# Transformer layer: forgetting attention, gated linear recurrence, output projection, feed-forward block

A Trainium2 kernel in Tile, and a series of changes to it. Each change is traced through the code, then its result is given.

The kernel takes four token tiles, the last with 32 extra sample tokens, through norm, input projections, FoX attention, an HGRN recurrence, the output projection and a feed-forward block. Weights and activations are split into high and low F32R parts, and `mm3` forms each of its products from three matmuls that accumulate in PSUM. The Python class `Flow` keeps a modelled clock: `dense` emits the projection strips and calls `pump` at their yields, and generators that are due (tails, `build`, `attention`) emit their instructions in between. That emission order fixes the order in which the tiles of a tag are first written, so it decides whether slots come free. The counts `fox_done`, `mix_done`, `att_done` and `out_done`, together with the `row_use` lock, decide when a generator may start.

## The inputs

The reference program's inputs, by name, type and shape:

~~~text
x_prompt: float32 [1, 2048, 1024]
x_sample: float32 [1, 32, 1024]
cache_fox_k: float32 [1, 1, 256, 8, 64]
cache_fox_v: float32 [1, 1, 256, 8, 64]
cache_fox_logf: float32 [1, 1, 256, 8]
state_hgrn: float32 [1, 1, 4, 128, 128]
norm1: float32 [1, 1024]
w_in: float32 [1, 1024, 3592]
b_fox_f: float32 [1, 8]
q_norm_gain: float32 [1, 64]
k_norm_gain: float32 [1, 64]
hgrn_lb_logits: float32 [2, 512]
hgrn_out_norm: float32 [1, 512]
w_out: float32 [1, 1024, 1024]
norm2: float32 [1, 1024]
w_up: float32 [1, 1024, 4096]
w_down: float32 [1, 4096, 1024]
~~~

## The kernel

This version passes the check below. Parts that the changes do not touch are left out, as marked.

~~~python
import heapq
from contextlib import ExitStack
import concourse.bass as bass
import concourse.tile as tile
from concourse import mybir
from concourse.masks import make_identity
from concourse._compat import with_exitstack
F32 = mybir.dt.float32
F32R = mybir.dt.float32r
U32 = mybir.dt.uint32
AF = mybir.ActivationFunctionType
ALU = mybir.AluOpType
AX = mybir.AxisListType
PSUM = bass.MemoryType.PSUM
DRAM = bass.MemoryType.DRAM
P = 128
D = 1024
KT = D // P
T = 2048
TS = 32
PAST = 256
NK = PAST + TS
HB = 8
DH = 64
HA = 4
CH = 64
FF = 4096
EPS = 1e-6
NEG = -1.0e30
QN = [512, 512, 512, 544]
QCH = [[(0, 512)], [(0, 512)], [(0, 512)], [(0, 272), (272, 272)]]
QT = [[(0, 128), (128, 128), (256, 128), (384, 128)]] * 3 + [
    [(0, 128), (128, 128), (256, 128), (384, 128), (512, 32)]
]
class Flow:
    def __init__(self):
        self.t = 0.0
        self.n = 0
        self.q = []
    def spawn(self, gen, lat=0.0):
        self.n += 1
        heapq.heappush(self.q, (self.t + lat, self.n, gen))
    def step(self):
        due, n, gen = heapq.heappop(self.q)
        self.t = max(self.t, due)
        lat = next(gen, None)
        if lat is not None:
            heapq.heappush(self.q, (self.t + lat, n, gen))
    def pump(self):
        while self.q and self.q[0][0] <= self.t:
            self.step()
    def until(self, cond):
        while not cond():
            self.step()
    def dense(self, *gens):
        for g in gens:
            for _ in g:
                self.pump()
# ... lines 59 to 66 left out
):
# ... lines 68 to 70 left out
    def mm(out, lhsT, rhs, start, stop):
        n = rhs.free_size()
        if rhs.dtype == F32:
            flow.t += max(n, 32) * 4 * 0.00042
        else:
            flow.t += n * 0.00042 if n >= 256 else 0.213
        pe.matmul(out, lhsT, rhs, start=start, stop=stop)
    def tp(out, in_, idn):
        flow.t += 0.109
        pe.transpose(out, in_, idn)
# ... lines 81 to 89 left out
    dram = ctx.enter_context(tc.tile_pool(name="dram", bufs=1, space=DRAM))
    const = ctx.enter_context(tc.tile_pool(name="const", bufs=1))
    acts = ctx.enter_context(tc.tile_pool(name="acts", bufs=2))
    wpool = ctx.enter_context(tc.tile_pool(name="wpool", bufs=2))
    rows = ctx.enter_context(tc.tile_pool(name="rows", bufs=2))
    small = ctx.enter_context(tc.tile_pool(name="small", bufs=4))
    att = ctx.enter_context(tc.tile_pool(name="att", bufs=2))
    ps_mm = ctx.enter_context(tc.tile_pool(name="ps_mm", bufs=2, space=PSUM))
    ps_tr = ctx.enter_context(tc.tile_pool(name="ps_tr", bufs=2, space=PSUM))
    ps_x = ctx.enter_context(tc.tile_pool(name="ps_x", bufs=3, space=PSUM))
    ps_o = ctx.enter_context(tc.tile_pool(name="ps_o", bufs=1, space=PSUM))
    KS = dram.tile([HB, P, T], F32, name="KS")
    QS = dram.tile([HB, P, T], F32, name="QS")
    VS = dram.tile([T, HB, P], F32, name="VS")
    NC = dram.tile([HB, 2, T], F32, name="NC")
    MIX = dram.tile([T + TS, D], F32, name="MIX")
    X2 = dram.tile([T + TS, D], F32, name="X2")
    KSS = dram.tile([TS, HB * DH], F32, name="KSS")
    QSS = dram.tile([TS, HB * DH], F32, name="QSS")
    VSS = dram.tile([TS, HB * DH], F32, name="VSS")
    NCS = dram.tile([HB, NK], F32, name="NCS")
    act.preload_act_table_set("natural_log_exp_and_others")
    ident = const.tile([P, P], F32, name="ident")
    make_identity(nc, ident)
    identr = const.tile([P, P], F32R, name="identr")
    dve.tensor_copy(identr, ident)
    init = ExitStack()
    ipool = init.enter_context(tc.tile_pool(name="init", bufs=1))
    zero = ipool.tile([P, 512], F32, name="zero")
    dve.memset(zero, 0.0)
    wq = const.tile([P, 512], F32, name="wq")
    pool.affine_select(out=wq, in_=zero, compare_op=ALU.is_ge, fill=NEG, base=384,
                       pattern=[[-1, 512]], channel_multiplier=1)
    wk = const.tile([P, P], F32, name="wk")
    pool.affine_select(out=wk, in_=zero[:, 0:P], compare_op=ALU.is_ge, fill=NEG, base=0,
                       pattern=[[1, P]], channel_multiplier=-1)
    ones = const.tile([P, P], F32, name="ones")
    dve.memset(ones, 1.0)
    tri = const.tile([P, P], F32, name="tri")
    pool.affine_select(out=tri, in_=ones, compare_op=ALU.is_ge, fill=0.0, base=0,
                       pattern=[[1, P]], channel_multiplier=-1)
    phalf = const.tile([P, 8], F32, name="phalf")
    pool.memset(phalf, -0.5)
    sel = const.tile([P, 65], F32R, name="sel")
    dve.tensor_copy(sel, zero[:, 0:65])
    dve.tensor_copy(sel[:, 64:65], ones[:, 0:1])
    kg = const.tile([P, DH], F32, name="kg")
    sp.dma_start(kg, k_gain[0].partition_broadcast(P))
    qg = const.tile([P, DH], F32, name="qg")
    sp.dma_start(qg, q_gain[0].partition_broadcast(P))
    dve.tensor_scalar(qg, qg, float(DH) ** -0.5, None, op0=ALU.mult)
    bfox = const.tile([P, HB], F32, name="bfox")
    sp.dma_start(bfox, b_fox_f[0].partition_broadcast(P))
    og = const.tile([P, HA], F32, name="og")
    sp.dma_start(og, out_norm[0].rearrange("(h p) -> p h", p=P))
    lbl = const.tile([P, 2, HA], F32, name="lbl")
    sp.dma_start(lbl, lb_logits.rearrange("r (h p) -> p r h", p=P))
    lmx = const.tile([P, HA], F32, name="lmx")
    dve.tensor_tensor(lmx, lbl[:, 0, :], lbl[:, 1, :], op=ALU.max)
    lex = const.tile([P, 2, HA], F32, name="lex")
    for r in range(2):
# ... lines 151 to 154 left out
    lb = const.tile([P, HA], F32, name="lb")
    dve.tensor_tensor(lb, lex[:, 0, :], lmx, op=ALU.mult)
    oml = const.tile([P, HA], F32, name="oml")
    dve.tensor_scalar(oml, lb, -1.0, 1.0, op0=ALU.mult, op1=ALU.add)
    kBs = []
    for i in range(4):
        t = const.tile([98, 512], F32R, name=f"kB{i}")
        dve.tensor_copy(t[64:98, :], zero[64:98, :])
        dve.tensor_copy(t[96:98, :].rearrange("p (a b) -> p a b", b=P),
                        ones[96:98, :].unsqueeze(1).to_broadcast([2, 4, P]))
        kBs.append(t)
    qCs = []
    for i in range(2):
        t = const.tile([98, 512], F32R, name=f"qC{i}")
        dve.tensor_copy(t[64:98, :], zero[64:98, :])
        dve.tensor_copy(t[64:66, :].rearrange("p (a b) -> p a b", b=P),
                        ones[64:66, :].unsqueeze(1).to_broadcast([2, 4, P]))
        qCs.append(t)
    mpads = []
    for i in range(2):
        t = const.tile([P, 4, 98], F32R, name=f"mpad{i}")
        dve.tensor_copy(t, zero[:, 0:392].rearrange("p (a b) -> p a b", b=98))
        mpads.append(t)
    init.close()
    def rstd(out, ss, n, cnt):
        pool.tensor_scalar(out, ss, 1.0 / cnt, EPS, op0=ALU.mult, op1=ALU.add)
        pool.tensor_tensor(out, out, phalf[0:out.shape[0], 0:n], op=ALU.pow)
    def load_w(src, kt, ncols, pfx):
        raw = wpool.tile([P, kt, ncols], F32, tag="wraw", name=f"wr{pfx}", bufs=2)
        sp.dma_start(raw, src.rearrange("(k p) c -> p k c", p=P))
        hi = wpool.tile([P, kt, ncols], F32R, tag="whi", name=f"wh{pfx}")
        act.copy(hi, raw)
        lo = wpool.tile([P, kt, ncols], F32R, tag="wlo", name=f"wl{pfx}")
        pool.tensor_tensor(lo, raw, hi.bitcast(F32), op=ALU.subtract)
        return hi, lo
    def mm3(out, wh, wl, ah, al, kts):
        n = len(kts)
        for i, (kw, ka) in enumerate(kts):
            if i:
                yield
            mm(out, wh(kw), ah(ka), start=(i == 0), stop=False)
            mm(out, wh(kw), al(ka), start=False, stop=False)
            mm(out, wl(kw), ah(ka), start=False, stop=(i == n - 1))
    uid = [0]
    def nid():
        uid[0] += 1
        return uid[0]
    def new_acts(q):
        n = QN[q]
        u = nid()
        hi = acts.tile([P, KT, n], F32R, tag="ahi", name=f"ahi{u}")
        lo = acts.tile([P, KT, n], F32R, tag="alo", name=f"alo{u}")
        return hi, lo
    def to_acts(row, w, hi, lo, t0):
        for g in range(2):
            tr = ps_tr.tile([P, 4, P], F32, tag="tr", name=f"ta{nid()}")
            for j in range(4):
                kt = 4 * g + j
                tp(tr[:, j, 0:w], row[0:w, kt * P:(kt + 1) * P], ident[0:w, 0:w])
            act.copy(hi[:, 4 * g:4 * g + 4, t0:t0 + w], tr[:, :, 0:w])
            dve.tensor_tensor(lo[:, 4 * g:4 * g + 4, t0:t0 + w], tr[:, :, 0:w],
                              hi.bitcast(F32)[:, 4 * g:4 * g + 4, t0:t0 + w], op=ALU.subtract)
            yield 1.2
    def tok_rows(pr, sm, q, t0, w):
        if t0 < 512:
            return pr[q * 512 + t0:q * 512 + t0 + w, :]
        return sm[0:w, :]
    def load_gain(src):
        gb = const.tile([P, D], F32, tag="gbc", name=f"gbc{nid()}")
        sp.dma_start(gb, src.partition_broadcast(P))
        return gb
    row_use = []
    def build(q, getrow, done, gb=None):
        while row_use:
            yield 0.5
        row_use.append(1)
        hi, lo = new_acts(q)
        def prep(t0, w):
            row = rows.tile([P, D], F32, tag="row", name=f"row{nid()}")
            sp.dma_start(row[0:w, :], getrow(q, t0, w))
            if gb is not None:
                ss = small.tile([P, 2], F32, tag="ss", name=f"ss{nid()}")
                for g in range(2):
                    junk = ps_tr.tile([P, 512], F32, tag="tr", name=f"junk{nid()}")
                    act.activation(junk[0:w, :], row[0:w, 512 * g:512 * g + 512], AF.Square,
                                   accum_out=ss[0:w, g:g + 1])
                r = small.tile([P, 1], F32, tag="rs", name=f"rs{nid()}")
                pool.tensor_tensor(r[0:w, :], ss[0:w, 0:1], ss[0:w, 1:2], op=ALU.add)
                rstd(r[0:w, :], r[0:w, :], 1, D)
                dve.scalar_tensor_tensor(out=row[0:w, :], in0=row[0:w, :], scalar=r[0:w, :],
                                         in1=gb[0:w, :], op0=ALU.mult, op1=ALU.mult)
            return row, w, t0
        lat = 4.0 if gb is None else 7.5
        ts = QT[q]
        cur = prep(*ts[0])
        for i in range(len(ts)):
            nxt = prep(*ts[i + 1]) if i + 1 < len(ts) else None
            yield lat if i == 0 else lat - 3.0
            row, w, t0 = cur
            yield from to_acts(row, w, hi, lo, t0)
            cur = nxt
        done[q] = (hi, lo)
        row_use.clear()
    tmp_stack = ExitStack()
    tmp = tmp_stack.enter_context(tc.tile_pool(name="tmp", bufs=12))
    def tt(shape, dt=F32, tag="t", bufs=None):
        return tmp.tile(shape, dt, tag=tag, name=f"{tag}{nid()}", bufs=bufs)
    smask = tmp.tile([P, 544], F32, tag="smask", name="smask", bufs=1)
    dve.memset(smask, 1.0)
    dve.memset(smask[:, 0:512].rearrange("p (c s) -> p c s", s=CH)[:, :, 0], 0.0)
    dve.memset(smask[:, 512:513], 0.0)
    ATs = []
    for i in range(2):
        t = tmp.tile([P, 4, P], F32, tag=f"AT{i}", name=f"AT{i}", bufs=1)
        dve.memset(t, 0.0)
        ATs.append(t)
    def strip(col, A, qs, evac):
        hi, lo = load_w(w_in[:, col:col + P], KT, P, nid())
        for q in qs:
            ah, al = A[q]
            for c0, n in QCH[q]:
                ps = ps_mm.tile([P, 512], F32, tag="mm", name=f"mm{nid()}")
                yield from mm3(ps[:, 0:n], lambda k: hi[:, k, :], lambda k: lo[:, k, :],
                               lambda k: ah[:, k, c0:c0 + n], lambda k: al[:, k, c0:c0 + n],
                               [(k, k) for k in range(KT)])
                g = evac(q, c0, n, ps)
# ... lines 281 to 283 left out
    cprev = [None]
    fox_done = [0, 0, 0, 0]
    def fox_gate(A, qs):
        wf = wpool.tile([P, KT, HB], F32, tag="wf", name=f"wf{nid()}", bufs=1)
        sp.dma_start(wf, w_in[:, 3584:3592].rearrange("(k p) c -> p k c", p=P))
        w2 = wpool.tile([P, KT, 40], F32R, tag="w2", name=f"w2{nid()}", bufs=1)
# ... lines 290 to 292 left out
        for q in qs:
            ah, al = A[q]
            z = tt([HB, 544])
            for c0, n in QCH[q]:
                ps = ps_mm.tile([P, 512], F32, tag="mm", name=f"mm{nid()}")
# ... lines 298 to 304 left out
    def gate_tail(q, z):
            nt = len(QT[q])
            tr = ps_tr.tile([P, 8, HB], F32, tag="tr", name=f"tg{nid()}")
            for i, (t0, w) in enumerate(QT[q]):
                tp(tr[0:w, i, :], z[:, t0:t0 + w], ident[0:HB, 0:HB])
            X = small.tile([P, 5, HB], F32, tag="lx", name=f"lx{nid()}", bufs=2)
            Y = small.tile([P, 5, HB], F32, tag="ly", name=f"ly{nid()}", bufs=2)
            U = small.tile([P, 5, HB], F32, tag="lu", name=f"lu{nid()}", bufs=2)
            E = small.tile([P, 5, HB], F32, tag="le", name=f"le{nid()}", bufs=2)
            parts = [(P, 0, 4)] + ([(TS, 4, 1)] if nt == 5 else [])
            for w, a, m in parts:
# ... lines 316 to 323 left out
                ez = small.tile([P, 5, HB], F32, tag="lz", name=f"lz{nid()}", bufs=2)[s]
# ... lines 325 to 334 left out
            lt = ps_tr.tile([HB, 512], F32, tag="tr", name=f"tl{nid()}")
# ... lines 336 to 343 left out
            cprev[0] = small.tile([HB, 1], F32, tag="cl", name=f"cl{nid()}", bufs=2)
# ... lines 345 to 352 left out
            if nt == 5:
                sp.dma_start(nls, X[0:TS, 4, :])
                cg = small.tile([P, 2, HB], F32, tag="cg", name="cg", bufs=1)
                sp.dma_start(cg, cache_logf[0, 0].rearrange("(t p) h -> p t h", p=P))
                st = ps_tr.tile([HB, 512], F32, tag="tr", name=f"tl{nid()}")
# ... lines 358 to 367 left out
                sp.dma_start(NCS, ns[:, 0:NK])
            fox_done[q] += 1
    def fox_kq(A, qs, s, which):
        base = 2048 if which == "q" else 2560
        gain = qg if which == "q" else kg
        bufs = {}
        def evac(q, c0, n, ps):
            if c0 == 0:
                bufs[q] = tt([P, 544])
            act.copy(bufs[q][:, c0:c0 + n], ps[:, 0:n])
            if c0 + n == QN[q]:
                return finish(q, bufs[q])
        def norm(q, tr, w, m):
# ... lines 381 to 383 left out
            ss = small.tile([P, 8], F32, tag="kss", name=f"kss{nid()}")[0:w, 0:g]
            dve.tensor_reduce(out=ss, in_=sq.rearrange("p (g d) -> p g d", d=DH), axis=AX.X, op=ALU.add)
            r = small.tile([P, 8], F32, tag="krs", name=f"krs{nid()}")[0:w, 0:g]
# ... lines 387 to 394 left out
        def finish(q, z):
            tr = ps_tr.tile([P, 512], F32, tag="tr", name=f"tk{nid()}")
# ... lines 397 to 403 left out
            tb = ps_tr.tile([P, 512], F32, tag="tr", name=f"tk{nid()}")
# ... lines 405 to 410 left out
            S = QS if which == "q" else KS
            first, second = (hi, lo) if which == "q" else (lo, hi)
            for e in range(2):
# ... lines 414 to 416 left out
                sp.dma_start(S[h, 64:128, cols], second.bitcast(F32)[64 * e:64 * e + 64, 0:512])
            fox_done[q] += 1
            if QN[q] > 512:
                yield 1.0
                tr = ps_tr.tile([P, 512], F32, tag="tr", name=f"tk{nid()}")
# ... lines 422 to 426 left out
                else:
                    sp.dma_start(QSS[:, s * P:(s + 1) * P], kn)
                fox_done[q] += 1
        yield from strip(base + s * P, A, qs, evac)
    def fox_v(A, qs, s):
        bufs = {}
        def evac(q, c0, n, ps):
            if c0 == 0:
                bufs[q] = tt([P, 544])
            act.copy(bufs[q][:, c0:c0 + n], ps[:, 0:n])
            if c0 + n == QN[q]:
                return finish(q, bufs[q])
        def finish(q, z):
            tr = ps_tr.tile([P, 512], F32, tag="tr", name=f"tv{nid()}")
# ... lines 441 to 447 left out
            for e in range(2):
# ... lines 449 to 452 left out
                sp.dma_start(VS[q * 512:(q + 1) * 512, 2 * s + e, :].rearrange("(t p) c -> p t c", p=P),
                             hl.bitcast(F32)[:, 0:512].rearrange("p (t c) -> p t c", c=P))
            fox_done[q] += 1
            yield 0.5
            if QN[q] > 512:
                tr = ps_tr.tile([P, 512], F32, tag="tr", name=f"tv{nid()}")
# ... lines 459 to 462 left out
                sp.dma_start(VSS[:, s * P:(s + 1) * P], v[0:TS, 0:P])
                fox_done[q] += 1
        yield from strip(3072 + s * P, A, qs, evac)
    FOX_N = [13, 13, 13, 25]
    def fox(A, qs):
        yield from fox_gate(A, qs)
        for s in range(4):
            yield from fox_kq(A, qs, s, "k")
            yield from fox_v(A, qs, s)
            yield from fox_kq(A, qs, s, "q")
    S_cur = [None] * HA
    h_done = [0] * HA
    mix_done = [0] * 4
    att_done = [0] * 4
    hg_done = [0] * 4
    at_busy = [False, False]
    MIX_N = [HA + HB, HA + HB, HA + HB, HA + HB + 1]
    def c3(a):
        return a.rearrange("p (c s) -> p c s", s=CH)
    def hgrn(A, qs, h):
        st = {q: {} for q in qs}
        if S_cur[h] is None:
            S_cur[h] = tmp.tile([P, P], F32, tag=f"S{h}", name=f"S{h}i", bufs=2)
            dve.memset(S_cur[h], 0.0)
        def evac_f(q, c0, n, ps):
            d = st[q]
# ... lines 489 to 504 left out
            cols = small.tile([P, 3, 9], F32, tag="hc", name=f"hc{nid()}", bufs=4)
# ... lines 506 to 519 left out
            ec = small.tile([P, 3, 9], F32, tag="he", name=f"he{nid()}", bufs=4)
# ... lines 521 to 527 left out
        def evac_q(q, c0, n, ps):
# ... lines 529 to 536 left out
            EL = ec[:, 2, 0:8].rearrange("p (i two) -> p i two", two=2)
            cc = small.tile([P, 4, 8], F32, tag="hcc", name=f"hcc{nid()}", bufs=4)
            fq = cc[:, 0, :].rearrange("p (i two) -> p i two", two=2)
            fk = cc[:, 1, :].rearrange("p (i two) -> p i two", two=2)
            xq = cc[:, 2, 0:4]
            dec = cc[:, 3, 0:4]
            dve.tensor_copy(fq[:, :, 0], E1[:, :, 0])
            dve.tensor_tensor(fq[:, :, 1], E1[:, :, 1], EL[:, :, 0], op=ALU.mult)
            dve.tensor_tensor(fk[:, :, 0], E2[:, :, 0], EL[:, :, 1], op=ALU.mult)
            dve.tensor_copy(fk[:, :, 1], E2[:, :, 1])
            dve.tensor_tensor(xq, E1[:, :, 1], E2[:, :, 0], op=ALU.mult)
            dve.tensor_tensor(dec, EL[:, :, 0], EL[:, :, 1], op=ALU.mult)
            QE = tt([P, 544])
            dve.tensor_tensor(c3(QE[:, 0:512]), c3(qr[:, 0:512]),
                              cc[:, 0, :].unsqueeze(2).to_broadcast([P, 8, CH]), op=ALU.mult)
            QX = tt([P, 4, CH], tag="qx", bufs=2)
# ... lines 553 to 555 left out
            dve.tensor_tensor(c3(K2[:, 0:512]), c3(kr[:, 0:512]),
                              cc[:, 1, :].unsqueeze(2).to_broadcast([P, 8, CH]), op=ALU.mult)
            return q_tail(q, d, qr, kr, QE, QX, K2, ec, dec)
        def q_tail(q, d, qr, kr, QE, QX, K2, ec, dec):
            n = QN[q]
            yield 2.5
            while at_busy[q % 2]:
                yield 0.5
            at_busy[q % 2] = True
            ap = ps_x.tile([P, 4, P], F32, tag="x", name=f"xa{nid()}")
# ... lines 566 to 574 left out
            kp = ps_tr.tile([P, 4, P], F32, tag="tr", name=f"th{nid()}")
# ... lines 576 to 579 left out
            if n > 512:
                yield 0.5
                qt, ktl = qr[:, 512:544], kr[:, 512:544]
                ap = ps_x.tile([P, 512], F32, tag="x", name=f"xa{nid()}")
# ... lines 584 to 589 left out
                kp = ps_tr.tile([P, 512], F32, tag="tr", name=f"th{nid()}")
# ... lines 591 to 593 left out
                d.update(ats=ats, kts=kts)
            d.update(at=at, QE=QE, kt=kt_, dec=dec)
        def evac_i(q, c0, n, ps):
            d = st[q]
            if c0 == 0:
                d["z"] = tt([P, 544])
            z = d["z"]
            act.copy(z[:, c0:c0 + n], ps[:, 0:n])
            if c0 + n < QN[q]:
                return None
            return i_tail(q, d, z)
        def i_tail(q, d, z):
            vp = ps_tr.tile([P, 4, P], F32, tag="tr", name=f"th{nid()}")
# ... lines 607 to 611 left out
            yield 1.0
            while "kt" not in d or (q > 0 and h_done[h] != q):
                yield 0.5
            kt_ = d["kt"][:, 0:512].rearrange("p (i k) -> p i k", k=P)
            up = ps_x.tile([P, 4, P], F32, tag="x", name=f"xu{nid()}")
            for i in range(4):
                mm(up[:, i, :], kt_[:, i, :], v[:, i, :], start=True, stop=True)
            us = tt([P, 544])[:, 0:512].rearrange("p (i k) -> p i k", k=P)
            act.copy(us, up)
            yield 0.3
            op = ps_x.tile([P, 4, P], F32, tag="x", name=f"xo{nid()}")
            QE, at, dec = d["QE"], d["at"], d["dec"]
            for i in range(4):
                mm(op[:, i, :], QE[:, i * P:(i + 1) * P], S_cur[h], start=True, stop=False)
                mm(op[:, i, :], at[:, i, :], v[:, i, :], start=False, stop=True)
                sn = tmp.tile([P, P], F32, tag=f"S{h}", name=f"S{h}_{nid()}", bufs=2)
                dve.scalar_tensor_tensor(out=sn, in0=S_cur[h], scalar=dec[:, i:i + 1], in1=us[:, i, :],
                                         op0=ALU.mult, op1=ALU.add)
                S_cur[h] = sn
                yield 0.6
            h_done[h] += 1
            at_busy[q % 2] = False
            d["o"] = head_norm(op.rearrange("p i k -> p (i k)"), P, 4)
            if q == 3:
                sp.dma_start(ns_p[0, 0, h], S_cur[h])
            if QN[q] > 512:
                yield 0.5
                ec = d["ec"]
                vp = ps_tr.tile([P, 512], F32, tag="tr", name=f"th{nid()}")
                tp(vp[0:TS, 0:P], z[:, 512:544], ident)
# ... lines 642 to 646 left out
                xp_ = ps_x.tile([P, 512], F32, tag="x", name=f"xu{nid()}")
                mm(xp_[:, 0:P], d["kts"], vs, start=True, stop=True)
                mm(xp_[0:TS, P:2 * P], QE[:, 512:544], s0, start=True, stop=False)
                mm(xp_[0:TS, P:2 * P], d["ats"], vs, start=False, stop=True)
                sn = tt([P, P], tag="sn", bufs=1)
                dve.scalar_tensor_tensor(out=sn, in0=s0, scalar=ec[:, 2, 8:9], in1=xp_[:, 0:P],
                                         op0=ALU.mult, op1=ALU.add)
                sp.dma_start(ns_s[0, 0, h], sn)
                d["os"] = head_norm(xp_[0:TS, P:2 * P], TS, 1)
        def head_norm(op, w, m):
            sq = tt([P, 544])[0:w, 0:m * P]
            act.activation(sq, op, AF.Square)
            ss = small.tile([P, 8], F32, tag="kss", name=f"kss{nid()}")[0:w, 0:m]
            dve.tensor_reduce(out=ss, in_=sq.rearrange("p (g d) -> p g d", d=P), axis=AX.X, op=ALU.add)
            r = small.tile([P, 8], F32, tag="krs", name=f"krs{nid()}")[0:w, 0:m]
            rstd(r, ss, m, P)
            o = sq
            dve.tensor_tensor(o.rearrange("p (g d) -> p g d", d=P), op.rearrange("p (g d) -> p g d", d=P),
                              r.unsqueeze(2).to_broadcast([w, m, P]), op=ALU.mult)
            return o
# ... lines 667 to 682 left out
        def g_tail(q, d, g):
            n = QN[q]
            yield 2.0
            while ("o" not in d) or (n > 512 and "os" not in d):
                yield 0.5
            gp = ps_tr.tile([P, 512], F32, tag="tr", name=f"th{nid()}")
# ... lines 689 to 694 left out
            if n > 512:
                gp = ps_tr.tile([P, 512], F32, tag="tr", name=f"th{nid()}")
# ... lines 697 to 699 left out
                sp.dma_start(MIX[T:T + TS, h * P:(h + 1) * P], o)
            mix_done[q] += 1
            hg_done[q] += 1
        yield from strip(512 + h * P, A, qs, evac_f)
# ... lines 704 to 707 left out
    def att_load_q(h, qb):
        qA = att.tile([P, 512], F32R, tag="qA", name=f"qA{nid()}")
        sp.dma_start(qA.bitcast(F32), QS[h, :, qb * 512:(qb + 1) * 512])
        i = cnt["qc"] % 2
        cnt["qc"] += 1
        qC = qCs[i]
        sp.dma_start(qC.bitcast(F32)[0:64, :], QS[h, 0:64, qb * 512:(qb + 1) * 512])
        return qA, qC, mpads[i]
    def att_load_kb(h, kb, w):
        kB = kBs[2 * w + cnt[f"kb{w}"] % 2]
        cnt[f"kb{w}"] += 1
        sp.dma_start(kB.bitcast(F32)[0:64, :], KS[h, 64:128, kb * 512:(kb + 1) * 512])
        sp.dma_start(kB.bitcast(F32)[64:66, :], NC[h, :, kb * 512:(kb + 1) * 512])
        return kB
    def att_max(h, qb, qC, mpad):
        mc = small.tile([P, 4, 4], F32, tag="mc", name=f"mc{nid()}", bufs=2)
        for kb in range(qb + 1):
            kB = att_load_kb(h, kb, 0)
            for j in range(4):
                n = 512 if kb < qb else P * (j + 1)
                mx = ps_x.tile([P, 512], F32, tag="x", name=f"mx{nid()}")
                mm(mx[:, 0:n], qC[0:96, j * P:(j + 1) * P], kB[0:96, 0:n], start=True, stop=True)
                if kb == qb:
                    dve.tensor_tensor(mx[:, j * P:n], mx[:, j * P:n], wq[:, 384:512], op=ALU.add)
                dve.tensor_reduce(out=mc[:, j, kb:kb + 1], in_=mx[:, 0:n], axis=AX.X, op=ALU.max)
                yield
        nm = small.tile([P, 4], F32, tag="nm", name=f"nm{nid()}", bufs=2)
        dve.tensor_reduce(out=nm, in_=mc[:, :, 0:qb + 1], axis=AX.X, op=ALU.max, negate=True)
        dve.tensor_copy(mpad[:, :, 96], nm)
        dve.tensor_tensor(mpad[:, :, 97], nm, mpad.bitcast(F32)[:, :, 96], op=ALU.subtract)
        mt = ps_tr.tile([P, 4, P], F32R, tag="tr", name=f"mt{nid()}")
# ... lines 739 to 742 left out
    def att_main(h, qb, qA, qC):
        ot = ps_o.tile([P, 512], F32, tag="ot", name=f"ot{nid()}")
        acc = att.tile([P, 512], F32, tag="acc", name=f"acc{nid()}")
        last = 4 * qb + 3
        pv = None
        for kb in range(qb + 1):
            kB = att_load_kb(h, kb, 1)
            kA = att.tile([P, 512], F32R, tag="kA", name=f"kA{nid()}")
            sp.dma_start(kA.bitcast(F32), KS[h, :, kb * 512:(kb + 1) * 512])
            V = att.tile([P, 4, P], F32R, tag="V", name=f"V{nid()}")
# ... lines 753 to 755 left out
            for i in range(4):
# ... lines 757 to 759 left out
                st = ps_x.tile([P, 512], F32, tag="x", name=f"st{nid()}")
# ... lines 761 to 766 left out
                p = att.tile([P, 512], F32, tag="p", name=f"p{nid()}")
                act.activation(p[:, off:], st[:, off:], AF.Exp)
                ph = att.tile([P, 512], F32R, tag="ph", name=f"ph{nid()}")
                act.copy(ph[:, off:], p[:, off:])
                pl = att.tile([P, 512], F32R, tag="pl", name=f"pl{nid()}")
                dve.tensor_tensor(pl[:, off:], p[:, off:], ph.bitcast(F32)[:, off:], op=ALU.subtract)
                if kt == 0:
                    dve.tensor_copy(acc, p)
                else:
                    dve.tensor_tensor(acc[:, off:], acc[:, off:], p[:, off:], op=ALU.add)
                def pv(V=V, i=i, ph=ph, pl=pl, off=off, kt=kt):
                    mm(ot[:, off:], V[:, i, :], ph[:, off:], start=(kt == 0), stop=False)
                    mm(ot[:, off:], V[:, i, :], pl[:, off:], start=False, stop=(kt == last))
                yield pace[0]
        pv()
        ah = att.tile([P, 512], F32R, tag="ph", name=f"ach{nid()}")
        act.copy(ah, acc)
        al = att.tile([P, 512], F32R, tag="pl", name=f"acl{nid()}")
        dve.tensor_tensor(al, acc, ah.bitcast(F32), op=ALU.subtract)
        os = att.tile([P, 512], F32, tag="os", name=f"os{nid()}", bufs=1)
        act.copy(os[0:64, :], ot[0:64, :])
        dve.tensor_tensor(os[0:64, :], os[0:64, :], ot[64:128, :], op=ALU.add)
        flow.spawn(att_end(h, qb, ah, al, os), 2.0)
    def att_end(h, qb, ah, al, os):
        rs = ps_x.tile([P, 512], F32, tag="x", name=f"rs{nid()}")
        mm(rs[0:65, :], sel, ah, start=True, stop=False)
        mm(rs[0:65, :], sel, al, start=False, stop=True)
        act.copy(os[64:65, :], rs[64:65, :])
        yield 1.0
        tr = ps_tr.tile([P, 4, P], F32, tag="tr", name=f"to{nid()}")
        for j in range(4):
            tp(tr[:, j, 0:65], os[0:65, j * P:(j + 1) * P], ident[0:65, 0:65])
        r = small.tile([P, 4, 1], F32, tag="ro", name=f"ro{nid()}")
        dve.reciprocal(r, tr[:, :, 64:65])
        o = att.tile([P, 4, DH], F32, tag="o", name=f"o{nid()}", bufs=1)
        dve.tensor_tensor(o, tr[:, :, 0:64], r.to_broadcast([P, 4, DH]), op=ALU.mult)
        sp.dma_start(MIX[qb * 512:(qb + 1) * 512, 512 + h * DH:512 + (h + 1) * DH].rearrange("(t p) c -> p t c", p=P), o)
        mix_done[qb] += 1
        att_done[qb] += 1
    pace = [0.0]
    def attention(units, each):
        h, qb = units[0]
        qA, qC, mpad = att_load_q(h, qb)
        yield 3.0
        for _ in att_max(h, qb, qC, mpad):
            yield 0.6
        for i, (h, qb) in enumerate(units):
            pace[0] = each[qb]
            nx = None
            if i + 1 < len(units):
                h1, qb1 = units[i + 1]
                n = att_load_q(h1, qb1)
                nx = att_max(h1, qb1, n[1], n[2])
                steps, have = 4 * (qb1 + 1) + 2, 0
            m, tot = 0, 4 * (qb + 1)
            for lat in att_main(h, qb, qA, qC):
                m += 1
                yield lat / 2
                while nx is not None and have < steps * m // (tot + 1):
                    have += 1
                    if next(nx, -1) is None:
                        yield 0.3
                yield lat / 2
            if nx is not None:
                for _ in nx:
                    yield 0.6
                qA, qC, mpad = n
    sample_done = []
    def sample_attention():
        ck = cache_k[0, 0].rearrange("(t p) h d -> p t (h d)", p=P)
        cv = cache_v[0, 0].rearrange("(t p) h d -> p t (h d)", p=P)
        for hp in range(4):
# ... lines 839 to 847 left out
            for e in range(2):
# ... lines 849 to 854 left out
                tr = ps_tr.tile([P, 512], F32, tag="tr", name=f"ts{nid()}")
# ... lines 856 to 861 left out
                sps = ps_x.tile([P, 512], F32, tag="x", name=f"sx{nid()}")
                mm(sps[0:TS, 0:NK], kT[:, NK:320], kT[:, 0:NK], start=True, stop=True)
                dve.tensor_tensor(sps[0:TS, PAST:NK], sps[0:TS, PAST:NK], wq[0:TS, 384:416], op=ALU.add)
                nm = small.tile([P, 1], F32, tag="snm", name=f"snm{nid()}")
                dve.tensor_reduce(out=nm[0:TS], in_=sps[0:TS, 0:NK], axis=AX.X, op=ALU.max, negate=True)
                p = tt([TS, NK], tag="sp", bufs=1)
                l = small.tile([P, 1], F32, tag="sl", name=f"sl{nid()}")
# ... lines 869 to 871 left out
                pt = ps_tr.tile([P, 512], F32, tag="tr", name=f"ts{nid()}")
# ... lines 873 to 879 left out
                ov = ps_x.tile([P, 512], F32, tag="x", name=f"so{nid()}")
# ... lines 881 to 884 left out
            sp.dma_start(MIX[T:T + TS, 512 + hp * P:512 + (hp + 1) * P], om)
        mix_done[3] += 1
        sample_done.append(1)
    out_done = [0] * 4
    def out_proj(q, M, ffp):
        mh, ml = M[q]
        for s in range(KT):
            cs = slice(s * P, (s + 1) * P)
            hi, lo = load_w(w_out[:, cs], KT, P, nid())
            xt = ffp.tile([P, 5, P], F32, tag="xt", name=f"xt{nid()}", bufs=2)
# ... lines 895 to 897 left out
            ob = ffp.tile([P, 544], F32, tag="r", name=f"ob{nid()}", bufs=1)
            for c0, n in QCH[q]:
                ps = ps_mm.tile([P, 512], F32, tag="mm", name=f"mm{nid()}")
                yield from mm3(ps[:, 0:n], lambda k: hi[:, k, :], lambda k: lo[:, k, :],
                               lambda k: mh[:, k, c0:c0 + n], lambda k: ml[:, k, c0:c0 + n],
                               [(k, k) for k in range(KT)])
                act.copy(ob[:, c0:c0 + n], ps[:, 0:n])
                yield
            flow.spawn(out_tail(q, cs, xt, ob), 0.8)
    def out_tail(q, cs, xt, ob):
        tr = ps_tr.tile([P, 4, P], F32, tag="tr", name=f"tx{nid()}")
# ... lines 909 to 912 left out
        if q == 3:
            tr = ps_tr.tile([P, 4, P], F32, tag="tr", name=f"tx{nid()}")
# ... lines 915 to 919 left out
    GS = 4
    NG = FF // (GS * P)
    def ffn(q, H, ffp, inner=None, at=None):
        hh, hl = H[q]
        yac = ffp.tile([P, KT, 544], F32, tag="yac", name=f"yac{nid()}", bufs=1)
        def up(f, us):
            hi, lo = load_w(w_up[:, f * P:(f + 1) * P], KT, P, nid())
            uh = ffp.tile([P, 544], F32R, tag="uh", name=f"uh{nid()}", bufs=GS + 1)
            ul = ffp.tile([P, 544], F32R, tag="ul", name=f"ul{nid()}", bufs=GS + 1)
            for c0, n in QCH[q]:
                ps = ps_mm.tile([P, 512], F32, tag="mm", name=f"mm{nid()}")
                yield from mm3(ps[:, 0:n], lambda k: hi[:, k, :], lambda k: lo[:, k, :],
                               lambda k: hh[:, k, c0:c0 + n], lambda k: hl[:, k, c0:c0 + n],
                               [(k, k) for k in range(KT)])
                r = ffp.tile([P, 544], F32, tag="r", name=f"r{nid()}", bufs=1)
# ... lines 935 to 938 left out
                yield
            us.append((uh, ul))
        def down(g, us):
            for dp in range(KT // 2):
                hi, lo = load_w(w_down[g * GS * P:(g + 1) * GS * P, dp * 256:(dp + 1) * 256], GS, 256, nid())
                for e in range(2):
                    dt = 2 * dp + e
                    ws = slice(e * P, (e + 1) * P)
                    for c0, n in QCH[q]:
                        ps = ps_mm.tile([P, 512], F32, tag="mm", name=f"mm{nid()}")
                        yield from mm3(ps[:, 0:n], lambda k: hi[:, k, ws], lambda k: lo[:, k, ws],
                                       lambda k: us[k][0][:, c0:c0 + n], lambda k: us[k][1][:, c0:c0 + n],
                                       [(k, k) for k in range(GS)])
                        ya = yac[:, dt, c0:c0 + n]
                        if g == 0:
                            dve.tensor_copy(ya, ps[:, 0:n])
                        else:
                            dve.tensor_tensor(ya, ya, ps[:, 0:n], op=ALU.add)
                        yield
        prev = None
        for g in range(NG):
            us = []
            for f in range(GS):
                yield from up(g * GS + f, us)
                if f == 0 and prev is not None:
                    yield from down(g - 1, prev)
            prev = us
            if g == at:
                yield from inner()
        yield from down(NG - 1, prev)
        flow.spawn(ffn_tail(q, yac), 0.8)
    def ffn_tail(q, yac):
        while row_use:
            yield 0.5
        row_use.append(1)
        for t0, w in QT[q]:
            row = rows.tile([P, D], F32, tag="row", name=f"yr{nid()}")
            g0 = q * 512 + t0
            sp.dma_start(row[0:w, :], X2[g0:g0 + w, :])
            for g in range(2):
                tr = ps_tr.tile([P, 4, P], F32, tag="tr", name=f"ty{nid()}")
                for j in range(4):
                    tp(tr[0:w, j, :], yac[:, 4 * g + j, t0:t0 + w], ident)
                rs = row[0:w, 512 * g:512 * g + 512]
                dve.tensor_tensor(rs, rs, tr[0:w].rearrange("p j c -> p (j c)"), op=ALU.add)
                yield 0.8
            sp.dma_start(tok_rows(yp, ys, q, t0, w), row[0:w, :])
        row_use.clear()
    gb1 = load_gain(norm1[0])
    A, M, H = {}, {}, {}
    def xrow(q, t0, w):
        return tok_rows(xp, xs, q, t0, w)
    def mixrow(q, t0, w):
        return MIX[q * 512 + t0:q * 512 + t0 + w, :]
    def x2row(q, t0, w):
        return X2[q * 512 + t0:q * 512 + t0 + w, :]
    def after(cond, make):
        while not cond():
            yield 0.5
        yield from make()
    def start(cond, make):
        flow.spawn(after(cond, make))
    def heads(qs, hs):
        for h in hs:
            yield from hgrn(A, qs, h)
    PACE = [2.0, 2.0, 2.6, 3.5]
    flow.spawn(build(0, xrow, A, gb1))
    flow.until(lambda: 0 in A)
    flow.spawn(build(1, xrow, A, gb1))
    flow.dense(fox(A, (0,)))
    flow.until(lambda: 1 in A)
    flow.dense(fox(A, (1,)))
    start(lambda: fox_done[0] == FOX_N[0] and fox_done[1] == FOX_N[1],
          lambda: attention([(h, qb) for qb in (0, 1) for h in range(HB)], PACE))
    flow.dense(heads((0, 1), (0, 1)), heads((0,), (2, 3)))
    flow.spawn(build(2, xrow, A, gb1))
    flow.dense(heads((1,), (2, 3)))
    flow.until(lambda: 2 in A)
    flow.spawn(build(3, xrow, A, gb1))
    flow.dense(fox(A, (2,)))
    flow.until(lambda: 3 in A)
    flow.dense(fox(A, (3,)))
    start(lambda: fox_done[2] == FOX_N[2] and fox_done[3] == FOX_N[3] and att_done[1] == HB,
          lambda: attention([(h, qb) for qb in (2, 3) for h in range(HB)], PACE))
    start(lambda: fox_done[3] == FOX_N[3], sample_attention)
    flow.dense(heads((2, 3), (0, 1)), heads((2,), (2, 3)))
    start(lambda: mix_done[0] == MIX_N[0], lambda: build(0, mixrow, M))
    flow.dense(heads((3,), (2, 3)))
    flow.until(lambda: all(g == HA for g in hg_done) and sample_done)
    tmp_stack.close()
    ffp = ctx.enter_context(tc.tile_pool(name="ffp", bufs=2))
    gb2 = load_gain(norm2[0])
    def pre_ffn(q):
        start(lambda: mix_done[q] == MIX_N[q], lambda: build(q, mixrow, M))
    def out_then_norm(q):
        flow.until(lambda: q in M)
        yield from out_proj(q, M, ffp)
        start(lambda: out_done[q] == KT, lambda: build(q, x2row, H, gb2))
    pre_ffn(1)
    flow.dense(out_then_norm(0))
    flow.dense(out_then_norm(1))
    flow.until(lambda: 0 in H)
    flow.dense(ffn(0, H, ffp))
    flow.until(lambda: 1 in H)
    pre_ffn(2)
    flow.dense(ffn(1, H, ffp, lambda: out_then_norm(2), 4))
    flow.until(lambda: 2 in H)
    pre_ffn(3)
    flow.dense(ffn(2, H, ffp, lambda: out_then_norm(3), 4))
    flow.until(lambda: 3 in H)
    flow.dense(ffn(3, H, ffp))
    flow.until(lambda: not flow.q)
_INS = ['x_prompt', 'x_sample', 'cache_fox_k', 'cache_fox_v', 'cache_fox_logf', 'state_hgrn',
        'norm1', 'w_in', 'b_fox_f', 'q_norm_gain', 'k_norm_gain', 'hgrn_lb_logits', 'hgrn_out_norm',
        'w_out', 'norm2', 'w_up', 'w_down']
_OUTS = [((1, 2048, 1024), 'float32'), ((1, 32, 1024), 'float32'),
# ... lines 1055 to 1058 left out
def kernel(**inputs):
# ... lines 1060 to 1066 left out
    for name in _INS:
        a = _np.ascontiguousarray(inputs[name])
        arrays[f"in_{name}_dram"] = a
        args.append(nc.dram_tensor(f"in_{name}_dram", a.shape, _mybir.dt.from_np(a.dtype), kind="ExternalInput").ap())
    for i, (shape, dtype) in enumerate(_OUTS):
        dt = _mybir.dt.from_np(_np.dtype(dtype))
        args.append(nc.dram_tensor(f"out_{i}_dram", shape, dt, kind="ExternalOutput").ap())
# ... lines 1074 to 1078 left out
~~~

## The check

Each version is built for the chip and then run in the instruction-level simulator with its race detector on. The run must end, and the outputs must be finite and agree with the reference within bounds. A version can fail by a data race (a PSUM bank conflict among them), a semaphore race, a deadlock, NaN or inf, wrong values, a read of memory that it has not written, or a refusal by the build. The simulator fills memory that was never written with NaN and refuses most reads of bytes that still belong to an earlier tile. Tile gives a tile its slot at its first write; tiles of one tag take their slots in the order in which the code first writes them, while other ready work may be reordered; a deadlock over slots is found when the kernel is built.

## Change 1, to the kernel above

This one passes the check and is taken as given; a later change starts from it.

~~~diff
--- before.py
+++ after.py
@@ -190,7 +190,7 @@
     def mm3(out, wh, wl, ah, al, kts):
         n = len(kts)
         for i, (kw, ka) in enumerate(kts):
-            if i:
+            if i and i % 2 == 0:
                 yield
             mm(out, wh(kw), ah(ka), start=(i == 0), stop=False)
             mm(out, wh(kw), al(ka), start=False, stop=False)
@@ -777,7 +777,7 @@
                 def pv(V=V, i=i, ph=ph, pl=pl, off=off, kt=kt):
                     mm(ot[:, off:], V[:, i, :], ph[:, off:], start=(kt == 0), stop=False)
                     mm(ot[:, off:], V[:, i, :], pl[:, off:], start=False, stop=(kt == last))
-                yield pace[0]
+                yield max(2.6, pace[0])
         pv()
         ah = att.tile([P, 512], F32R, tag="ph", name=f"ach{nid()}")
         act.copy(ah, acc)
@@ -968,9 +968,6 @@
         yield from down(NG - 1, prev)
         flow.spawn(ffn_tail(q, yac), 0.8)
     def ffn_tail(q, yac):
-        while row_use:
-            yield 0.5
-        row_use.append(1)
         for t0, w in QT[q]:
             row = rows.tile([P, D], F32, tag="row", name=f"yr{nid()}")
             g0 = q * 512 + t0
@@ -983,7 +980,6 @@
                 dve.tensor_tensor(rs, rs, tr[0:w].rearrange("p j c -> p (j c)"), op=ALU.add)
                 yield 0.8
             sp.dma_start(tok_rows(yp, ys, q, t0, w), row[0:w, :])
-        row_use.clear()
     gb1 = load_gain(norm1[0])
     A, M, H = {}, {}, {}
     def xrow(q, t0, w):
@@ -1001,7 +997,7 @@
     def heads(qs, hs):
         for h in hs:
             yield from hgrn(A, qs, h)
-    PACE = [2.0, 2.0, 2.6, 3.5]
+    PACE = [2.6, 2.6, 4.5, 4.5]
     flow.spawn(build(0, xrow, A, gb1))
     flow.until(lambda: 0 in A)
     flow.spawn(build(1, xrow, A, gb1))
~~~

## Change 2, to the kernel above

~~~diff
--- before.py
+++ after.py
@@ -1001,7 +1001,7 @@
     def heads(qs, hs):
         for h in hs:
             yield from hgrn(A, qs, h)
-    PACE = [2.0, 2.0, 2.6, 3.5]
+    PACE = [3.5, 3.5, 5.0, 5.0]
     flow.spawn(build(0, xrow, A, gb1))
     flow.until(lambda: 0 in A)
     flow.spawn(build(1, xrow, A, gb1))
~~~

The change raises the four `PACE` entries, so that successive key steps of `att_main` are emitted further apart in modelled time. Two things are to be checked: whether the later `mix_done` counts still order the `build` calls so that every `ahi` and `alo` slot can be released, and whether `attention` work emitted during `out_proj` and `ffn` shares `ps_tr` with `build` and `ffn_tail` without a circular wait.

`ahi` and `alo` have two slots each. `build(0, mixrow, M)` is started after `heads((2,), (2, 3))`, the last reader of `A[2]`, and `pre_ffn(1)` after the last reader of `A[3]`. Slower attention can put `H[0]` ahead of `M[1]`, but `H[0]` starts only once `out_proj` has emitted every read of `M[0]`, so the two find the slots of `A[3]` and `M[0]` in either order. `H[1]` follows `out_proj` of tile 1, `M[2]` follows `ffn(0`, `H[2]` follows `out_proj` of tile 2, and `M[3]` and `H[3]` repeat that pair. Each slot's last read is emitted before its successor.

`build` and `ffn_tail` both pass `while row_use`, so one generator at a time uses the two `row` slots, and `prep` of a row follows `to_acts` of the row it replaces. Their `tr` tiles are written and last read between two yields. Attention loads `QS`, `KS`, `VS` and `NC`, which neither of them writes. `att_end` is due 2.0 after its unit and steps lie at least 3.5 apart, so `ah` and `al` are read before the second `ph`. Every wait points to earlier work.

Verdict: it passes the check.

Result: the version passed the check.

## Change 3, on top of change 2

~~~diff
--- before.py
+++ after.py
@@ -190,7 +190,7 @@
     def mm3(out, wh, wl, ah, al, kts):
         n = len(kts)
         for i, (kw, ka) in enumerate(kts):
-            if i:
+            if i and i % 2 == 0:
                 yield
             mm(out, wh(kw), ah(ka), start=(i == 0), stop=False)
             mm(out, wh(kw), al(ka), start=False, stop=False)
@@ -777,7 +777,7 @@
                 def pv(V=V, i=i, ph=ph, pl=pl, off=off, kt=kt):
                     mm(ot[:, off:], V[:, i, :], ph[:, off:], start=(kt == 0), stop=False)
                     mm(ot[:, off:], V[:, i, :], pl[:, off:], start=False, stop=(kt == last))
-                yield pace[0]
+                yield max(2.6, pace[0])
         pv()
         ah = att.tile([P, 512], F32R, tag="ph", name=f"ach{nid()}")
         act.copy(ah, acc)
@@ -1018,7 +1018,7 @@
     flow.dense(fox(A, (2,)))
     flow.until(lambda: 3 in A)
     flow.dense(fox(A, (3,)))
-    start(lambda: fox_done[2] == FOX_N[2] and fox_done[3] == FOX_N[3] and att_done[1] == HB,
+    start(lambda: fox_done[2] == FOX_N[2] and fox_done[3] == FOX_N[3] and mix_done[1] >= HB,
           lambda: attention([(h, qb) for qb in (2, 3) for h in range(HB)], PACE))
     start(lambda: fox_done[3] == FOX_N[3], sample_attention)
     flow.dense(heads((2, 3), (0, 1)), heads((2,), (2, 3)))
~~~

The change halves the yields in `mm3`, floors the wait in `att_main` at 2.6, and starts the second `attention` generator on `mix_done[1] >= HB`. Two things are to be checked: whether that count guarantees that no unit of the first `attention` generator still needs `qCs`, `mpads` or `kBs`, and whether the sparser `flow.pump` calls preserve an emission order in which `ps_x` and `ps_tr` slots come free.

`mix_done[1]` counts two kinds of work: `g_tail` adds 4 and `att_end` adds up to 8, so `>= HB` holds after four attention units with `qb` = 1. With `PACE` at 3.5 the floor of 2.6 does nothing. The first generator's 96 steps wait 336, and `att_max` of the successor units adds 107 × 0.3; the 56 strip blocks before FoX ends take about 289. Four units are unprotected. The running unit uses one of the two `qCs`, its successor the other, and the newcomer's `att_load_q` rewrites the first, which would give wrong scores.

`mm3` now pumps every six matmuls, 1.29 apart, and serves both generators at the same points. The newcomer needs 14 waits summing to 10.8 to reach `att_main`; a running unit has eight steps of two 1.75 waits. Its `qA` is third in a tag of two, so it waits until the running unit's last `st` is computed. Its own `st` therefore stalls, its `p` is the next to be written, and all later `p` tiles queue behind it. Three `st` tiles then occupy `ps_x`. The running unit's remaining `st` finds no slot, never frees its `qA`, and the circle is closed when the kernel is built, before any score is computed. `ps_tr` plays no part.

Verdict: it deadlocks.

Result: the version deadlocked.

~~~text
DeadlockException: Deadlock detected!
Tile row2064_10309 (needed by I-10310, InstDMACopy from kernel.py::234) is waiting for a slot of tag 'row' of pool 'rows' (bufs=2); all of that tag's slots are held by row2037_10164, row2038_10166.
Tile qA1747_8876 (needed by I-8877, InstDMACopy from kernel.py::710) is waiting for a slot of tag 'qA' of pool 'att' (bufs=2); all of that tag's slots are held by qA1554_7976, qA1728_8789.
Tile kA1912_9626 (needed by I-9627, InstDMACopy from kernel.py::751) is waiting for a slot of tag 'kA' of pool 'att' (bufs=2); all of that tag's slots are held by kA1809_9133, kA1820_9189.
Tile V1913_9628 (needed by I-9629, InstDMACopy from kernel.py::753) is waiting for a slot of tag 'V' of pool 'att' (bufs=2); all of that tag's slots are held by V1810_9135, V1821_9191.
[cut]
~~~

## Change 4, to the kernel above

~~~diff
--- before.py
+++ after.py
@@ -625,7 +625,7 @@
                 mm(op[:, i, :], QE[:, i * P:(i + 1) * P], S_cur[h], start=True, stop=False)
                 mm(op[:, i, :], at[:, i, :], v[:, i, :], start=False, stop=True)
                 sn = tmp.tile([P, P], F32, tag=f"S{h}", name=f"S{h}_{nid()}", bufs=2)
-                dve.scalar_tensor_tensor(out=sn, in0=S_cur[h], scalar=dec[:, i:i + 1], in1=us[:, i, :],
+                dve.scalar_tensor_tensor(out=sn, in0=S_cur[h], scalar=dec[:, i:i + 1], in1=up[:, i, :],
                                          op0=ALU.mult, op1=ALU.add)
                 S_cur[h] = sn
                 yield 0.6
@@ -777,7 +777,7 @@
                 def pv(V=V, i=i, ph=ph, pl=pl, off=off, kt=kt):
                     mm(ot[:, off:], V[:, i, :], ph[:, off:], start=(kt == 0), stop=False)
                     mm(ot[:, off:], V[:, i, :], pl[:, off:], start=False, stop=(kt == last))
-                yield pace[0]
+                yield max(2.6, pace[0])
         pv()
         ah = att.tile([P, 512], F32R, tag="ph", name=f"ach{nid()}")
         act.copy(ah, acc)
~~~

The change makes the state update in `i_tail` read `up` from PSUM instead of its SBUF copy `us`, and floors the wait in `att_main` at 2.6. Two things are to be checked: whether the three `x` slots of `ps_x` suffice with `up` held through the whole state loop beside `op`, and whether `att_end` is emitted early enough to release its `ph` and `pl` tiles for the next unit.

`up` now has its last reader in the update for `i` = 3, so `up` is held across the loop's first three `yield 0.6` and `op` across all four, leaving one of three `x` slots while both are held. The remaining instructions of that loop read `QE`, `at`, `v`, `dec`, `S_cur[h]` and `up` and write `op` and `sn`; none takes a new `x` tile. `xp_` is created only after `head_norm` has read `op`. `at_busy` admits one head per parity of `q`, so at most two `i_tail` generators hold an `up` at once; one `x` slot is left for the first `op`, and its loop then waits for no further `x` tile, so both of its slots come free. `in1=up[:, i, :]` is the only PSUM tensor input of the update, within the limit of one that the PSUM page of the Trainium skill gives for VectorE, and `us` held the same fp32 values.

`ah` and `al` occupy one `ph` and one `pl` slot until `att_end`, due 2.0 after the spawn. The next unit's first `ph` takes the slot that the closing `pv()` frees. Its second comes at least 1.3 + 1.3 = 2.6 later, and `Flow.step` pops the smaller due time, so the matmuls on `ah` and `al` are emitted first. Later attention shifts the builds, but `row_use` still admits one at a time.

Verdict: it passes the check.

Result: the version passed the check.

## Change 5, on top of change 1

~~~diff
--- before.py
+++ after.py
@@ -968,6 +968,9 @@
         yield from down(NG - 1, prev)
         flow.spawn(ffn_tail(q, yac), 0.8)
     def ffn_tail(q, yac):
+        while row_use:
+            yield 0.5
+        row_use.append(1)
         for t0, w in QT[q]:
             row = rows.tile([P, D], F32, tag="row", name=f"yr{nid()}")
             g0 = q * 512 + t0
@@ -980,6 +983,7 @@
                 dve.tensor_tensor(rs, rs, tr[0:w].rearrange("p j c -> p (j c)"), op=ALU.add)
                 yield 0.8
             sp.dma_start(tok_rows(yp, ys, q, t0, w), row[0:w, :])
+        row_use.clear()
     gb1 = load_gain(norm1[0])
     A, M, H = {}, {}, {}
     def xrow(q, t0, w):
~~~

The change makes `ffn_tail` wait for `row_use`, hold it while it emits its rows, and clear it afterwards. Two things are to be checked: whether a `ffn_tail` delayed by the lock still reads `yac` without a circular wait against the next `ffn` that needs its single slot, and whether every holder of `row_use` clears it without depending on a generator that waits for it.

`yac` has `bufs=1`, and the next `ffn` first writes it in `down(0, ...)`, after five `up` strips. `ffn_tail` is due 0.8 after its `ffn`. For tiles 0 and 1 the generator that can hold `row_use` then is the `build` into `M` of tile 2 or tile 3, whose waits sum to 4.0 + 3 × 1.0 + 8 × 1.2 = 16.6 for four row tiles and 20 for five. That build reads `MIX`, written by attention and `g_tail`, and touches no `yac`. The inner `out_then_norm` starts after 20 `up` strips and four `down` passes, about 185 in matmul time, so the tail's `tr` tiles precede those of `out_tail` and of the `H` build. For tile 2, `ffn(3` starts only after `3 in H`, with no build left. A waiting `yac` write therefore depends only on the tail, and the tail on nothing after it.

Between `row_use.append(1)` and `row_use.clear()`, `build` yields `lat`, `lat - 3.0` and 1.2, and `ffn_tail` yields 0.8. No holder tests a condition there, so each reaches its `clear` by time alone. The waiter polls every 0.5 and then finds all earlier `row` reads already emitted.

Verdict: it passes the check.

Result: the version passed the check.
